# A change to a kernel

A Trainium2 kernel in Tile. Each change is traced through the code before it is run; then its result is given, and at the end why.

## The inputs

From the reference program:

~~~python
D_MODEL = 1024
BATCH = 1
SEQ = 512
DEPTH = 1
HEAD_DIM = 64
N_HEADS_FOX = 8
N_HEADS_DIL = 8
D_FOX = N_HEADS_FOX * HEAD_DIM
D_DIL = N_HEADS_DIL * HEAD_DIM
D_MIX = D_FOX + D_DIL
D_PROJ = 3 * D_FOX + 3 * D_DIL + N_HEADS_FOX
DIL_PATTERNS = ((128, 1), (512, 4), (2048, 16))
BLOCK = 128
ROPE_THETA = 10000.0
N_GROUPS = 4
EXPERTS_PER_GROUP = 8
N_EXPERTS = N_GROUPS * EXPERTS_PER_GROUP
TOP_K_INNER = 2
D_EXPERT = 512
EPS = 1e-6
NEG = -1e30
FORGET_BIAS_INIT = 3.0
kernel_name = "hymba_fox_dilated_hmoe_block"
_drawn_inputs = setup_inputs
def setup_inputs(seed: int = 0) -> dict:
    key = jax.random.key(seed)
    ks = jax.random.split(key, 20)
    f32 = jnp.float32
    def nrm(k, shape, scale):
        return jax.random.normal(k, shape, f32) * scale
    def gain(k, shape):
        return 1.0 + 0.02 * jax.random.normal(k, shape, f32)
    return {
        "x": jax.random.normal(ks[0], (BATCH, SEQ, D_MODEL), f32),
        "norm_mix": gain(ks[1], (DEPTH, D_MODEL)),
        "w_in": nrm(ks[2], (DEPTH, D_MODEL, D_PROJ), D_MODEL ** -0.5),
        "b_forget": FORGET_BIAS_INIT + 0.1 * jax.random.normal(ks[3], (DEPTH, N_HEADS_FOX), f32),
        "q_norm_fox": gain(ks[4], (DEPTH, HEAD_DIM)),
        "k_norm_fox": gain(ks[5], (DEPTH, HEAD_DIM)),
        "q_norm_dil": gain(ks[6], (DEPTH, HEAD_DIM)),
        "k_norm_dil": gain(ks[7], (DEPTH, HEAD_DIM)),
        "out_norm_fox": gain(ks[8], (DEPTH, D_FOX)),
        "out_norm_dil": gain(ks[9], (DEPTH, D_DIL)),
        "w_out": nrm(ks[10], (DEPTH, D_MIX, D_MODEL), D_MIX ** -0.5),
        "norm_ffn": gain(ks[11], (DEPTH, D_MODEL)),
        "w_router_group": nrm(ks[12], (DEPTH, D_MODEL, N_GROUPS), D_MODEL ** -0.5),
        "b_router_group": nrm(ks[13], (DEPTH, N_GROUPS), 0.01),
        "w_router_expert": nrm(ks[14], (DEPTH, N_GROUPS, D_MODEL, EXPERTS_PER_GROUP), D_MODEL ** -0.5),
        "b_router_expert": nrm(ks[15], (DEPTH, N_GROUPS, EXPERTS_PER_GROUP), 0.01),
        "w_gate": nrm(ks[16], (DEPTH, N_EXPERTS, D_MODEL, D_EXPERT), D_MODEL ** -0.5),
        "w_up": nrm(ks[17], (DEPTH, N_EXPERTS, D_MODEL, D_EXPERT), D_MODEL ** -0.5),
        "w_down": nrm(ks[18], (DEPTH, N_EXPERTS, D_EXPERT, D_MODEL), D_EXPERT ** -0.5),
    }
def setup_inputs(seed=0):
    import zlib
    import numpy as np
    out = dict(_drawn_inputs(seed))
    spreads = {}
    factors = {'q_norm_fox': 10.724,
     'k_norm_fox': 3.373,
     'q_norm_dil': 3.165,
     'k_norm_dil': 3.597,
     'out_norm_dil': 9.021,
     'b_router_group': 29.127,
     'b_router_expert': 25.109,
     'out_norm_fox': 7.506,
     'norm_ffn': 5.72}
    for name, (base, spread) in spreads.items():
        noise = np.random.default_rng([zlib.crc32(name.encode()), seed]).standard_normal(out[name].shape)
        drawn = base * np.exp(spread * noise) if base else spread * noise
        out[name] = __import__('jax').numpy.asarray(drawn.astype(out[name].dtype))
    for name, factor in factors.items():
        out[name] = (out[name] * factor).astype(out[name].dtype)
    return out
~~~

## The kernel

This version passes the check below. Parts that the changes do not touch are left out, as marked.

~~~python
import math
from contextlib import ExitStack
import numpy as np
import concourse.bass as bass
import concourse.tile as tile
from concourse import mybir
from concourse.masks import make_identity
F32 = mybir.dt.float32
F32R = mybir.dt.float32r
BF16 = mybir.dt.bfloat16
FP16 = mybir.dt.float16
I32 = mybir.dt.int32
AF = mybir.ActivationFunctionType
OP = mybir.AluOpType
AX = mybir.AxisListType
PSUM = bass.MemoryType.PSUM
# ... lines 17 to 19 left out
FIRST = SEQ[0]
# ... lines 21 to 23 left out
PRM = dict(
    lag=[11, 12, 9, 5, 2, 2, 2, 0],
    steps=[(16, "q"), (19, "s0"), (19, "n0"), (21, "s1"), (21, "t0"), (22, "s2"), (22, "n1"), (22, "n2"),
        (24, "s3"), (24, "t1"), (25, "n3"), (26, "t2"), (28, "t3"), (30, "v"), (38, "m")],
    steps2=[(16, "q"), (18, "s0"), (19, "n0"), (21, "s1"), (22, "t0"), (22, "s2"), (22, "n1"), (23, "s3"),
        (24, "t1"), (24, "n2"), (25, "n3"), (26, "t2"), (28, "t3"), (30, "v"), (31, "m")],
    steps3=[(16, "q"), (19, "s0"), (19, "n0"), (20, "s1"), (21, "s2"), (21, "t0"), (21, "s3"), (23, "n1"),
        (24, "n2"), (24, "t1"), (25, "n3"), (25, "t2"), (26, "t3"), (27, "v"), (31, "m")],
    sw=[6, 9, 13, 13],
    bl=[14, 25, 23, 25],
    fg=[31, 62, 82],
    wo=[[115, 118, 114, 115], [126, 131, 127, 135], [135, 141, 141, 144], [145, 145, 146, 145]],
    rv=[[4, 0, 0], [4, 0, 1], [4, 0, 2], [4, 0, 3], [5, 0, 0], [5, 0, 1], [5, 0, 2], [7, 0, 1]],
    g=[5, 10, 7, 12, 6, 1, 1],
# ... lines 38 to 47 stand in the diff
def block(ctx, tc, A, out):
    nc = tc.nc
    v, act, pool, pe = nc.vector, nc.scalar, nc.gpsimd, nc.tensor
    ctx.enter_context(tc.manual_schedule())
    def spool(name, side, bufs=1):
        return tc.tile_pool(name=name, bufs=bufs, side=side, reuse_waits="tile")
# ... lines 54 to 58 left out
    pj = ctx.enter_context(tc.tile_pool(name="pj", bufs=2, space=PSUM))
    psS = ctx.enter_context(tc.tile_pool(name="psS", bufs=2, space=PSUM))
    psT = ctx.enter_context(tc.tile_pool(name="psT", bufs=2, space=PSUM))
    psO = ctx.enter_context(tc.tile_pool(name="psO", bufs=1, space=PSUM))
    psM = ctx.enter_context(tc.tile_pool(name="psM", bufs=1, space=PSUM))
    def pt_tile():
        return psT.tile([128, 4, 128], F32, name="pt")
    def warm(n):
        t = pt_tile()
        for j in range(n):
            pe.transpose(t[:, j % 4, :], ident, ident)
    ident = cp.tile([128, 128], F32, name="ident")
    make_identity(nc, ident)
# ... lines 72 to 75 left out
    colx = ks[:, 76:84]
# ... lines 77 to 80 left out
    hx = cp.tile([128, 4, 1024], F32, name="hx")
    xr = A["x"][0].rearrange("(i p) d -> p i d", p=128)
    xT = A["xt"].rearrange("(k p) t -> p k t", p=128)
    dmask = ap.tile([128, 512], F32, name="dmask", tag="bias1", bufs=1)
    cmask = ap.tile([128, 128], F32, name="cmask", bufs=1)
    ut = ap.tile([128, 512], F32, name="ut", tag="z", bufs=6)
    rope_t = ap.tile([128, 2, 2, 4, 64], F32, name="rope_t", tag="bias3", bufs=1)
    def bcast(a, n=128):
        return bass.AP(tensor=a.tensor, offset=a.offset, ap=[[0, n]] + list(a.ap))
    X = {}
# ... lines 91 to 98 left out
    def split_piece(p, j):
        n = ncol(p)
        at = SPLIT_AT[state["w"] % 6 if p != FIRST else 6 + j]
        return [t[:, a:a + 2 * n].rearrange("p (a c) -> p a c", a=2) for t, a in at]
    SPLIT_AT = [((wsu, 0), (wsu, 768)), ((wsu, 1536), (wsu, 2304)), ((wsa, 0), (wsa, 768)), ((wsa, 1536), (wsa, 2304)),
# ... lines 104 to 108 left out
    def load_w(p, parts=(0, 1, 2, 3), cut=(0, 2)):
# ... lines 110 to 113 left out
        for j in parts:
# ... lines 115 to 117 left out
            for lo, hi in zip(cut, cut[1:]):
                nc.sync.dma_start(w[j][:, lo:hi], src[:, lo:hi])
                yield
    def split_w(p, j, a=0, b=2):
# ... lines 122 to 125 left out
        raw, (hi, lo) = RW[p, j], W[p][j]
        act.activation(hi[:, a:b], raw[:, a:b], AF.Copy)
        v.tensor_sub(lo[:, a:b], raw[:, a:b], hi[:, a:b])
# ... lines 129 to 134 left out
    def load_xt(j):
        if j < 3:
            XR[j] = ap.tile([128, 2, 512], F32, name="xraw", tag=("PT0", "PT1", "bias3")[j], bufs=1)
        else:
            XR[j] = qkb[:, 1].rearrange("p (a b) d -> p a (b d)", a=2)
        cut = (0, 1, 2) if j == 0 else (0, 2)
        for lo, hi in zip(cut, cut[1:]):
            nc.sync.dma_start(XR[j][:, lo:hi], xT[:, 2 * j + lo:2 * j + hi, :])
            yield
    def split_x(j, cs=(0, 1)):
        if not X:
            X["h"] = ex.tile([128, 8, 512], F32R, name="xh")
            X["l"] = ex.tile([128, 8, 512], F32R, name="xl")
        xh, xl = X["h"], X["l"]
        for c in cs:
            k = 2 * j + c
            g = colv[:, k:k + 1]
            act.activation(xh[:, k, :], XR[j][:, c, :], AF.Copy, scale=g)
            v.scalar_tensor_tensor(xl[:, k, :], XR[j][:, c, :], g, xh[:, k, :], op0=OP.mult, op1=OP.subtract)
    def x_stat(i):
        scr = ap.tile([128, 1024], F32, name="scr", tag=("PT0", "PT1")[i % 2], bufs=1)
        act.activation(scr, hx[:, i, :], AF.Square, scale=1.0 / 32.0, accum_out=ms[:, i:i + 1])
    def x_rstd():
        pool.tensor_scalar(epsr, ms, EPS, None, op0=OP.add)
        pool.tensor_tensor(r_x, epsr, mhalf[:, 0:4], op=OP.pow)
        pool.tensor_scalar(epsr, epsr, EPS, None, op0=OP.mult)
    def load_rope():
        r = []
        for s in range(2):
            cs = ap.tile([128, 512], F32, name="cs", tag="z", bufs=6)
            nc.sync.dma_start(cs[:, :256], A["kt"][:, 256 * s:256 * s + 256])
            r.append(cs)
        gt = ap.tile([128, 512], F32, name="gains", tag="z", bufs=6)
        nc.sync.dma_start(gt[:, :K_GAIN], A["gains"])
        return r + [gt[:, :K_GAIN].rearrange("p (a s d) -> p a s d", a=2, s=2)]
    def prep_rope(r):
        for s in range(2):
            for a in range(2):
                pool.tensor_mul(rope_t[:, a, s], r[s][:, :256].rearrange("p (i d) -> p i d", d=64),
                                r[2][:, a, s].unsqueeze(1).to_broadcast([128, 4, 64]))
        for s in range(2):
            pool.tensor_scalar(rope_t[:, 1, s], rope_t[:, 1, s], -0.125, None, op0=OP.mult)
# ... lines 177 to 180 left out
    qkb = ex.tile([128, 2, 4, 256], F32, name="qkb")
    qks = ex.tile([128, 4, 512], F32R, name="qks")
# ... lines 183 to 185 left out
    def ip_mm(p, i, ks_):
        n = ncol(p)
        xh, xl = X["h"], X["l"]
# ... lines 189 to 195 left out
    def ip_half(p, i, half, mid):
        if half == 0 and (p, i) not in PJ:
            PJ[p, i] = pj.tile([128, 512], F32, name="pjt")
        ip_mm(p, i, range(4 * half, 4 * half + 2))
        mid()
        ip_mm(p, i, range(4 * half + 2, 4 * half + 4))
# ... lines 202 to 205 left out
    def ip_evac(p, i):
# ... lines 207 to 210 left out
        sq = ap.tile([128, 256], F32, name="sq", bufs=1)
# ... lines 212 to 239 left out
    def tr_qk(p):
        QT[p] = []
        for a in range(2):
# ... lines 243 to 245 left out
            hi, lo = (qks[:, 2 * a + x] for x in range(2))
# ... lines 247 to 256 left out
    def forget():
# ... lines 258 to 261 left out
        act.activation(e, a, AF.Exp, scale=-1.0)
# ... lines 263 to 276 left out
        v.scalar_tensor_tensor(b, b, -2.0, a, op0=OP.mult, op1=OP.add)
        yield
    def forget2():
# ... lines 280 to 282 left out
        csb = ap.tile([8, 512], F32, name="csb", tag="z", bufs=6)
# ... lines 284 to 286 left out
    def bias_load(p, i):
        n = 128 * (i + 1)
        b = ap.tile([128, 2, n], F32, name=f"bias{i}", bufs=(2, 1, 1, 1)[i])
        BI[p, i] = b
        nc.sync.dma_start(b, bcast(cscr[2 * p:2 * p + 2, :n]))
        pool.tensor_add(b[:, :, n - 128:n], b[:, :, n - 128:n], cmask.unsqueeze(1).to_broadcast([128, 2, 128]))
    Z, PT, SQ = {}, {}, {}
    rg = cp.tile([128, 2, 4], F32, name="rg")
    MH, ML = {}, {}
    for p in range(8):
        if p == 0:
            mhl = [ex.tile([128, 2, 4, 2, 128], F32R, name=f"mhl0{c}") for c in "ab"]
        elif p == 4:
            mhl = [ex.tile([128, 4, 4, 2, 128], F32R, name="mhl1")]
        MH[p], ML[p] = ([t[:, :, p % 4, j] for t in mhl] for j in range(2))
    def s_mm(p, i):
# ... lines 303 to 305 left out
        for h in range(2):
            d = slice(64 * h, 64 * h + 64)
            t = slice(128 * i, 128 * i + 128)
            for q, k in ((qh, kh), (qh, kl), (ql, kh)):
                pe.matmul(pss[h][:, :n], q[d, t], k[d, :n], start=(k is kh and q is qh), stop=(q is ql))
        sm = ap.tile([128, 3, 2], F32, name="sm", bufs=6)
        for h in range(2):
            z = ap.tile([128, 512], F32, name="z", bufs=6)
            bias = BI[p, i][:, h, :] if p < 4 else dmask[:, 384 - 128 * i:512]
            nm, l = sm[:, 0, h:h + 1], sm[:, 1, h:h + 1]
            v.tensor_tensor_reduce(out=z[:, :n], in0=pss[h][:, :n], in1=bias, scale=1.0, scalar=3e38,
                                   op0=OP.add, op1=OP.min, accum_out=nm)
            act.activation(z[:, :n], z[:, :n], AF.Exp, bias=nm, scale=-1.0, accum_out=l)
            Z[p, i, h] = (z, sm)
    def norm(p, i):
# ... lines 321 to 323 left out
        for h in range(2):
            z = Z[p, i, h][0]
            v.tensor_scalar(z[:, :n], z[:, :n], sm[:, 2, h:h + 1], None, op0=OP.mult)
    def p_tr(p, i):
        if i == 0:
            PT[p] = [ap.tile([128, 4, 512], F32, name=f"PT{h}", bufs=1) for h in range(2)]
        for h in range(2):
            t = pt_tile()
            z = Z.pop((p, i, h))[0]
            for j in range(i + 1):
                pe.transpose(t[:, j, :], z[:, 128 * j:128 * j + 128], ident)
            v.tensor_copy(PT[p][h][:, :i + 1, 128 * i:128 * i + 128], t[:, :i + 1, :])
    def pv(p):
# ... lines 337 to 344 left out
        for j, (hi, lo) in enumerate(zip(MH[p], ML[p])):
            ot = o4[:, m * j:m * j + m]
            act.activation(hi, ot, AF.Copy, scale=g)
            v.scalar_tensor_tensor(lo, ot, g, hi, op0=OP.mult, op1=OP.subtract)
        if p % 4 == 0:
            SQ[p // 4] = ap.tile([128, 512], F32, name="osum", bufs=1)
            act.activation(SQ[p // 4], o, AF.Square)
        else:
            sq = ap.tile([128, 512], F32, name="osq", tag="z", bufs=6)
            act.activation(sq, o, AF.Square)
            pool.tensor_add(SQ[p // 4], SQ[p // 4], sq)
    def ssq_mm(p):
# ... lines 357 to 359 left out
        sq = SQ.pop(g)
        m = psM.tile([128, 512], F32, name="pm")
        for i in range(4):
            pe.matmul(m[:, i:i + 1], sq[:, 128 * i:128 * i + 128], ones1, start=True, stop=True)
        v.tensor_scalar(rg[:, g], m[:, :4], 1.0 / 512.0, EPS, op0=OP.mult, op1=OP.add)
# ... lines 365 to 368 left out
    ORAW = ((3072, 3584, 0, 512), (1024, 1536, 2048, 2560))
    OUTS = [[(t, at + 1024 * k, at + 1024 * k + 512) for k, (t, at) in enumerate(x)]
            for x in ([(wsu, 0)] * 4, [(wsa, 0)] * 4, [(wsb, 0)] * 2 + [(wsu, 0)] * 2, [(wsa, 0)] * 4)]
    def load_wo(s, k):
        g, n = OPS[s]
        at = ORAW[s % 2][k]
        nc.sync.dma_start(wr[:, at:at + 1024].rearrange("p (k d) -> p k d", k=2),
                       w_out[:, 4 * g + k:4 * g + k + 2, 512 * n:512 * n + 512])
    def split_wo(s, k):
        i, (t, h, l) = ORAW[s % 2][k], OUTS[s][k]
        raw, hi, lo = wr[:, i:i + 512], t[:, h:h + 512], t[:, l:l + 512]
        act.activation(hi, raw, AF.Copy)
        v.tensor_sub(lo, raw, hi)
        WO[s, k] = (hi, lo)
# ... lines 383 to 395 left out
    def op_ev(s, i, ps, cut=(0, 512)):
        g, n = OPS[s]
        for lo, hi in zip(cut, cut[1:]):
            ns = slice(512 * n + lo, 512 * n + hi)
            v.scalar_tensor_tensor(hx[:, i, ns], ps[:, lo:hi], rg[:, g, i:i + 1], hx[:, i, ns], op0=OP.mult, op1=OP.add)
    at = {}
    LAG = PRM["lag"]
    def put(h, f, *a, front=False):
        x = at.setdefault(h, [])
        x.insert(0 if front else len(x), (f, a))
    def do(h):
        for f, a in at.pop(h, []):
            f(*a)
    for s, p in enumerate(SEQ):
        b = 8 * s
        if s + 1 < 8:
            q = SEQ[s + 1]
            if s:
                for k in range(4):
                    put(2 * b + PRM["sw"][k], split_w, q, k, front=True)
            if s + 2 < 8:
                put(2 * b + 17, lambda q=SEQ[s + 2]: list(load_w(q)))
        b2 = 2 * b + LAG[s]
        for o, k in PRM["steps" if s < 4 else "steps2" if s < 7 else "steps3"]:
            f = dict(q=(tr_qk, p), v=(pv, p), m=(ssq_mm, p), s=(s_mm, p), n=(norm, p), t=(p_tr, p))[k[0]]
            put(b2 + o, *f, *(int(i) for i in k[1:]))
        if 0 <= p < 3:
            for i in range(4):
                put(b2 + PRM["bl"][i], bias_load, p + 1, i)
    fg = forget()
    for n in range(12):
# ... lines 427 to 433 stand in the diff
    def load_x():
        for n, w in (("h", (("w_gate", 3), ("w_up", 0))), ("l", (("w_up", 1), ("w_up", 2)))):
            n = "x" + n
            X[n] = ex.tile([128, 4096], F32, name="slot" + n, tag=n)
            for h in range(2):
                load_part(X[n], h, *w[h])
    def load_q(n, w, c):
        X[n] = ex.tile([128, 2048], F32, name="slot" + n, tag=n)
        load_part(X[n], 0, w, c)
    put(PRM["lx"], load_x)
    put(PRM["lq"][0], load_q, "qkb", "w_up", 3)
    put(PRM["lq"][1], load_q, "qks", "w_down", 0)
    for i in range(4):
        put(PRM["fg"][2], bias_load, 0, i)
    for g in range(4):
        for k in range(4):
            put(PRM["wo"][g][k], split_wo, g, k)
    for n, (g, k) in zip(PRM["lw"], [(g, k) for g in range(4) for k in (0, 2)]):
        put(n, load_wo, g, k)
    nc.sync.dma_start(ks, A["ks"])
    for j in range(4):
        for _ in zip(load_xt(j), load_w(FIRST, (j,), (0, 1, 2) if j == 0 else (0, 2))):
            pass
    warm(PRM["warm"][2])
    act.activation(kg, ones1, AF.Copy)
    CS = load_rope()
    for i in range(4):
        nc.sync.dma_start(hx[:, i, :], xr[:, i, :])
    for i in range(4):
        PJ[FIRST, i] = (pj if i < 2 else psS).tile([128, 512], F32, name="pjt" if i < 2 else "ps_s")
    for j in range(4):
# ... lines 465 to 469 left out
        list(load_w(SEQ[1], (j,)))
    load_tabs()
    v.tensor_mul(kg, colv[:, 24:25], colv[:, 25:26])
    v.tensor_scalar(kg, kg, -0.125, None, op0=OP.mult)
# ... lines 474 to 479 left out
    for j in range(4):
        split_w(SEQ[1], j)
        for i in PRM["fv"][j]:
# ... lines 483 to 485 left out
    fe = list(reversed(EB))
# ... lines 487 to 512 left out
    assert not at, at
    moe(ctx, tc, A, out, locals())
def moe(ctx, tc, A, out, G):
    nc = tc.nc
    v, act, pool, pe = nc.vector, nc.scalar, nc.gpsimd, nc.tensor
    hx, ident, mhalf, bcast, spool, pt_tile, warm, colv, colx, rb = (
# ... lines 519 to 561 stand in the diff
    pool.iota(pidx, pattern=[[0, 1]], base=0, channel_multiplier=1, **IMP)
    slt = me.tile([128, 128], BF16, name="slt")
    pool.tensor_scalar(slt, io, pidx, None, op0=OP.is_gt)
    one = me.tile([128, 128], BF16, name="one")
    pool.memset(one, 1.0)
# ... lines 567 to 577 stand in the diff
        sq = ms2[:, i]
        scr = me.tile([128, 512], F32, name="scr", tag="sg")
        for c in range(1 + n):
            m = 512 // (1 + n)
            at = 512 * n + m * c
            act.activation(scr[:, m * c:m * c + m], hx[:, i, at:at + m], AF.Square, scale=1.0 / 32.0,
                           accum_out=sq[:, n + c:n + c + 1])
        t = pt_tile()
        for k in range(4):
            pe.transpose(t[:, k, :], hx[:, i, 512 * n + 128 * k:512 * n + 128 * k + 128], ident)
        if n:
# ... lines 589 to 595 stand in the diff
    def route_logit(i, n, hT):
        pl = psM.tile([128, 512], F32, name="pm")
        for k in range(4):
            pe.matmul(pl[:, :36], hT[:, k, :], wrt[:, 4 * n + k, :], start=(k == 0), stop=(k == 3))
        if n == 0:
            v.tensor_copy(L[:, i, :], pl[:, :36])
            return
        r = ms2[:, i, 3:4]
        v.scalar_tensor_tensor(L[:, i, :], L[:, i, :], r, rb, op0=OP.mult, op1=OP.add)
        v.scalar_tensor_tensor(L[:, i, :], pl[:, :36], r, L[:, i, :], op0=OP.mult, op1=OP.add)
    def tmp(n, *shape, dt=F32, tag=None):
        return me.tile([128] + list(shape), dt, name=n, tag=tag or n)
    def bc(a, *shape):
        return a.to_broadcast([128] + list(shape))
    mg, fp = tmp("mg", 4, 1), tmp("fp", 4, 1)
    t4 = pen = tmp("t4", 4, 4)
    rt = me.tile([128, 4, 96], F32, name="rt", tag="ohs")
# ... lines 613 to 615 left out
    mb = tmp("mb", 4, 32, dt=BF16)
    def top2(i):
        zg, ze = L[:, i, 0:4], L[:, i, 4:36]
        r = fp[:, i]
        v.tensor_reduce(mg[:, i], zg, axis=AX.X, op=OP.max)
        yield
        v.scalar_tensor_tensor(t4[:, i], zg, mg[:, i], rev[:, :4], op0=OP.is_ge, op1=OP.mult)
        yield
        v.tensor_reduce(r, t4[:, i], axis=AX.X, op=OP.max)
        yield
        v.tensor_scalar(pen[:, i], rev[:, :4], r, -BIG, op0=OP.not_equal, op1=OP.mult)
        yield
        v.tensor_tensor(zm[:, i, :32].rearrange("p (g e) -> p g e", e=8), ze.rearrange("p (g e) -> p g e", e=8),
                        pen[:, i].unsqueeze(2).to_broadcast([128, 4, 8]), op=OP.add)
# ... lines 630 to 644 left out
    op_mm, op_ev, UNITS, pend = (G[k] for k in ("op_mm", "op_ev", "UNITS", "pend"))
# ... lines 646 to 653 left out
    code = tmp("code", 4, 32)
    PR = {}
    def ranks(tiles):
        pr = PR[tiles[0]] = psO.tile([128, 4, 128], F32, name="po")
        for i in tiles:
            for j in range(i + 1):
# ... lines 660 to 695 stand in the diff
        for i in range(4):
            for j in range(3):
                c = g3[:, j, i, 0:1]
                c = bass.AP(tensor=c.tensor, offset=c.offset, ap=[list(c.ap[0]), [2 + 2 * q, 2], [1, 2]])
                pe.matmul(p[:, 0:4], OHB[q][:, i, :], c, start=(i == 0 and j == 0), stop=(i == 3 and j == 2))
        ID[q] = me.tile([128, 3], F32, name="idf", bufs=3)
        v.tensor_copy(ID[q], p[:, 0:3])
        v.tensor_copy(ID[q][64:128, 2:3], p[64:128, 3:4])
    def x_first(ks, tiles):
# ... lines 705 to 716 stand in the diff
            x, t, g = XT[0][:, k, :], FT[k // 4][:, k % 4, :], colx[:, k:k + 1]
            if k % 2:
# ... lines 719 to 734 stand in the diff
        v.tensor_scalar(at, offs, ID[q][:, 1:2], None, op0=OP.add)
        v.tensor_tensor(OH[q][:, :512].rearrange("p (i t) -> p i t", t=128), at.unsqueeze(2).to_broadcast([128, 4, 128]),
                        io.unsqueeze(1).to_broadcast([128, 4, 128]), op=OP.is_equal)
    def early():
        G["st_wp"].close()
        nonlocal units
        sp = ctx.enter_context(spool("sp", "right"))
        r0 = sp.tile([128, 4096], F32, name="slotr0")
        r6 = ctx.enter_context(spool("sl2", "left")).tile([128, 2048], F32, name="slotr6")
        r5, r1 = (G["ex"].tile([128, 4096], F32, name="slot" + n, tag=n) for n in ("mhl1", "wr"))
        r4 = [G["ex"].tile([128, 2048], F32, name="slot" + n, tag=n) for n in ("mhl0a", "mhl0b")]
        G["m2_"] = ctx.enter_context(spool("m2", "right"))
# ... lines 747 to 754 stand in the diff
    route_u(*UNITS[8])
# ... lines 756 to 764 stand in the diff
        if u == 14:
# ... lines 766 to 774 stand in the diff
    FT = [x.tile([128, 4, 128], F32, name=n) for x, n in ((pj, "pjt"), (psS, "ps_s"))]
    run(gen[1:2])
    ranks([0, 1])
    code_of(0, 2)
    pick_a(0, 0, 2)
# ... lines 780 to 782 left out
    for t in FT:
        pe.matmul(t, zero, one.unsqueeze(1).to_broadcast([128, 4, 128]), start=True, stop=False)
    x_first(range(xr[0]), (0, 1))
    run(gen[2:3], PRM["g"][4])
    route_b()
    x_first(range(xr[0], 8), (0, 1))
    run(gen[2:], 9 - PRM["g"][4])
# ... lines 790 to 807 stand in the diff
        v.tensor_sub(t4, L[:, :, 0:4], bc(mg, 4, 4))
        v.tensor_sub(e12, m2, m1)
        v.tensor_sub(z, z, bc(m1, 4, 32))
        act.activation(t4, t4, AF.Exp)
        act.activation(e12, e12, AF.Exp)
        act.activation(z, z, AF.Exp)
        v.reduce_sum(sg_, t4, axis=AX.X)
        v.scalar_tensor_tensor(e12, e12, 1.0, sg_, op0=OP.add, op1=OP.mult)
# ... lines 816 to 819 left out
        v.tensor_copy(g3[:, 0], gr)
        v.tensor_sub(t, gr, g3[:, 0])
        v.tensor_copy(g3[:, 1], t)
        v.tensor_sub(g3[:, 2], t, g3[:, 1])
    def mm_in(q, u, fill=()):
        p = psS.tile([128, 512], F32, name="ps_s")
        for k in range(8):
            for e in range(2):
                pe.matmul(p[64 * e:64 * e + 64, :], XT[q][:, k, 64 * e:64 * e + 64], rows(q, u, e, k),
# ... lines 829 to 850 stand in the diff
        for n in ns:
            DN[q, n] = pj.tile([128, 512], F32, name="pjt")
        for k in range(4):
            for n in ns:
                for e in range(2):
                    pe.matmul(DN[q, n][64 * e:64 * e + 64, :], HT[q][:, k, 64 * e:64 * e + 64],
                              rows(q, 2, e, k)[:, 512 * n:512 * n + 512], start=(k == 0), stop=(k == 3))
            if 1 in ns and k % 2:
                load()
                load()
    def y_pair(q):
        return [me.tile([128, 512], F32R, name=f"y{c}", tag=f"y{c}") for c in "hl"]
    def ev_down(q, n):
        yh, yl = YH[q, n] = y_pair(q)
        p = DN.pop((q, n))
        g = ID[q][:, 2:3]
        act.activation(yh, p, AF.Copy, scale=g)
        v.scalar_tensor_tensor(yl, p, g, yh, op0=OP.mult, op1=OP.subtract)
    OV = {}
    def over_prep():
# ... lines 871 to 873 left out
        te, ca, cb = tmp("te", 32), tmp("ca", 32), tmp("cb", 32)
        v.tensor_scalar(te, p[:, :32], 64.0, None, op0=OP.is_gt)
        for j in range(1, 4):
            v.scalar_tensor_tensor(te, p[:, :32], 64.0 + 128.0 * j, te, op0=OP.is_gt, op1=OP.add)
        cur, nxt = te, ca
        for d in (1, 2, 4, 8, 16):
            pool.tensor_copy(nxt[:, :d], cur[:, :d])
            pool.tensor_add(nxt[:, d:], cur[:, d:], cur[:, :32 - d])
            cur, nxt = nxt, (cb if nxt is ca else ca)
        pool.tensor_sub(te, cur, te)
        c2 = me.tile([128, 4, 32], F32, name="c2", tag="L")
        pool.tensor_scalar(nxt, te, 128.0, -64.0, op0=OP.mult, op1=OP.add)
        pool.tensor_add(c2, code, nxt.unsqueeze(1).to_broadcast([128, 4, 32]))
        nt = me.tile([128, 1], I32, name="nt")
        pool.tensor_copy(nt, cur[:, 31:32])
        gi = tmp("gi", 1)
        pool.memset(gi, 0.0)
        OV.update(lo=te, hi=cur, scr=nxt, c2=c2, gi=gi, nt=nt)
    def over_loop():
        lo, hi, a, c2, gi = (OV[k] for k in ("lo", "hi", "scr", "c2", "gi"))
# ... lines 894 to 900 stand in the diff
            v.reduce_sum(ef, a, axis=AX.X)
            v.tensor_copy(ei, ef)
            e = nc.sync.value_load(ei[0:1, 0:1], min_val=0, max_val=31)
            W = []
            for j, w in enumerate((wg, wu, wd)):
                d, f = 4096 // w.shape[2] // 2, w.shape[2]
# ... lines 907 to 913 stand in the diff
            t1 = me.tile([128, 4, 32], F32, name="t1", tag="yh")
            eb = eo.unsqueeze(1).to_broadcast([128, 4, 32])
            v.tensor_mul(t1, c2, eb)
            v.reduce_sum(sel, t1, axis=AX.X)
# ... lines 918 to 934 stand in the diff
            gl = me.tile([128, 512], F32, name="sg")
            for u in range(2):
                p = psS.tile([128, 512], F32, name="ps_s")
# ... lines 938 to 946 stand in the diff
                p = pj.tile([128, 512], F32, name="pjt")
                yh, yl = YH[Q, n] = y_pair(Q)
                for k in range(4):
                    pe.matmul(p, HT[Q][:, k, :], W[2][k][:, 512 * n:512 * n + 512], start=(k == 0), stop=(k == 3))
                act.activation(yh, p, AF.Copy, scale=idf[:, 2:3])
                v.scalar_tensor_tensor(yl, p, idf[:, 2:3], yh, op0=OP.mult, op1=OP.subtract)
                for i in range(4):
                    comb(Q, n, i, True)
            v.tensor_scalar(gi, gi, 1.0, None, op0=OP.add)
    def comb(q, n, i, store=False):
        yh, yl = YH[q, n]
        ns = slice(512 * n, 512 * n + 512)
# ... lines 959 to 961 left out
            p = psO.tile([128, 512], F32, name="po") if i in (0, 2) else psM.tile([128, 512], F32, name="pm")
        oh = OH[q][:, 128 * i:128 * i + 128]
        pe.matmul(p, oh, yh, start=True, stop=False)
        pe.matmul(p, oh, yl, start=False, stop=True)
        v.tensor_add(hx[:, i, ns], hx[:, i, ns], p)
# ... lines 967 to 973 stand in the diff
                for e in range(2):
                    pe.matmul(p[64 * e:64 * e + 64, :hi - lo], HT[q][:, k, 64 * e:64 * e + 64],
                              rows(q, 2, e, k)[:, lo:hi], start=(k == 0), stop=(k == 3))
            return p
        yy = {}
        def ev(q, lo, hi, p):
# ... lines 980 to 986 stand in the diff
            v.scalar_tensor_tensor(y[1], p[:, :n], g, y[0], op0=OP.mult, op1=OP.subtract)
            return y
        y = ev(*seg[0], down(*seg[0]))
        for c, (q, lo, hi) in enumerate(seg):
            n, ns = hi - lo, slice(lo, hi)
            if c + 1 < len(seg):
                nxt = down(*seg[c + 1])
            os = []
            for j in range(2):
                o = psS.tile([128, 512], F32, name="ps_s") if j else psM.tile([128, 512], F32, name="pm")
                o = o[:, :2 * n].rearrange("p (i n) -> p i n", n=n)
                for i in range(2):
                    for x in y:
                        t = 256 * j + 128 * i
                        pe.matmul(o[:, i], OH[q][:, t:t + 128], x, start=(x is y[0]), stop=(x is y[1]))
                os.append(o)
            if c + 1 < len(seg):
# ... lines 1004 to 1045 stand in the diff
            combs(q, 0)
            ev_down(q, 1)
            if q == 1:
                over_prep()
    finish()
    over_loop()
def host(x, norm_mix, w_in, b_forget, q_norm_fox, k_norm_fox, q_norm_dil, k_norm_dil, out_norm_fox, out_norm_dil,
         w_out, norm_ffn, w_router_group, b_router_group, w_router_expert, b_router_expert, w_gate, w_up, w_down):
# ... lines 1054 to 1060 left out
    rope = rope.reshape(2, 4, 128, 64).transpose(2, 0, 1, 3).reshape(128, 512)
# ... lines 1062 to 1069 left out
    def cols(a):
        return a.reshape(-1, 128).T
    def rows(a):
        return np.broadcast_to(a.reshape(1, -1), (128, a.size))
    pad = np.zeros((128, 6), f)
    sw = [g[0][np.r_[0:64, 32:64, 0:32]] for g in (q_norm_dil, k_norm_dil)]
# ... lines 1076 to 1082 stand in the diff
        idx = [np.arange(b + 512 * t, b + 512 * t + 128) for t in range(3)]
        if j == 0:
            idx.append(np.arange(3072, 3080))
        wq.append(w_in[0][:, np.concatenate(idx)].reshape(8, 128, -1).transpose(1, 0, 2).reshape(128, -1))
    wr = np.concatenate([w_router_group[0], w_router_expert[0].transpose(1, 0, 2).reshape(1024, 32)], 1)
    return dict(x=ca(x), xt=ca(x[0].T), wq=ca(np.concatenate(wq, 1)), ks=ca(ks), kt=kt, gains=ca(np.concatenate([rows(sw[0]), rows(sw[1])], 1)),
                w_out=ca(w_out), norm_ffn=ca(norm_ffn), wrt=ca(wr.reshape(8, 128, 36).transpose(1, 0, 2).reshape(128, 288)),
                w_gate=ca(w_gate), w_up=ca(w_up), w_down=ca(w_down))
def kernel(**inputs):
# ... lines 1092 to 1096 left out
    A = {k: nc.dram_tensor(f"in_{k}_dram", a.shape, mybir.dt.from_np(a.dtype), kind="ExternalInput").ap()
         for k, a in arrays.items()}
    out = nc.dram_tensor("out_0_dram", (1, 512, 1024), F32, kind="ExternalOutput").ap()
# ... lines 1100 to 1103 left out
~~~

## The check

Each version is built for the chip and then run in the instruction-level simulator with its race detector on. The run must end, and the outputs must be finite and agree with the reference within bounds. A version can fail by a data race, a semaphore race, a deadlock, NaN or inf, wrong values, a read of memory that it has not written, or a refusal by the build. The simulator fills memory that was never written with NaN and refuses most reads of bytes that still belong to an earlier tile. Tile gives a tile its slot at its first write; tiles of one tag take their slots in the order in which the code first writes them, while other ready work may be reordered; a deadlock over slots is found when the kernel is built. The race detector takes semaphore waits and drains, with what follows from them, as order. Queue order serves between TensorE's matmuls and transposes, except in the row-tile case below; on another engine it does not order a compute instruction's write after an earlier compute instruction's read, whatever the distance. It also counts as data races, when nothing orders them, two engines on one PSUM bank and 32-partition quadrant, reads included; two matmuls from different row tiles of one tiling mode into one bank and quadrant; and two Pool instructions in which different Q7 cores both read or both write the same 16 partitions, the cores being counted from each operand's start partition. A wait on an engine's compute instruction covers its earlier compute instructions. Most reads of SBUF or PSUM bytes last written under another tensor's name are refused, padding included.

## Change 1, to the kernel above

~~~diff
--- before.py
+++ after.py
@@ -38,10 +38,9 @@
     warm=[1, 9, 16],
     xr=[3, 4, 0],
     lw=[96, 109, 111, 111, 119, 116, 133, 137],
-    cut=[[256, 512, 768], [256, 512, 768, 896]],
+    cut=[256, 512, 768, 896],
     lx=133,
     fv=[[0, 1], [2], [3], []],
-    sh=[14, 13],
     iq=1,
     lq=[127, 134],
 )
@@ -427,7 +426,7 @@
         put(PRM["fg"][0] + 2 * n, next, fg, None)
     put(PRM["fg"][1], forget2)
     def part_of(w, c):
-        return w[0][c % 2].rearrange("(p k) f -> p (k f)", p=128)[:, 2048 * (c // 2):2048 * (c // 2) + 2048]
+        return w[0][c % 2].rearrange("(h p k) f -> h p (k f)", h=2, p=128)[c // 2]
     def load_part(t, h, w, c):
         nc.sync.dma_start(t[:, 2048 * h:2048 * h + 2048], part_of(A[w], c))
     put(113, lambda: [load_part(slot_x, h, "w_gate", h) for h in range(2)])
@@ -519,43 +518,42 @@
         G[k] for k in ("hx", "ident", "mhalf", "bcast", "spool", "pt_tile", "warm", "colv", "colx", "rb"))
     pj, psS, psT, psO, psM, split_wo, OPS = (G[k] for k in ("pj", "psS", "psT", "psO", "psM", "split_wo", "OPS"))
     out = out[0]
-    NS = 21
+    NS = 22
     NP = 16
+    GONE = 1000
     G["st_ap"].close()
     me = ctx.enter_context(spool("me", "left"))
     wg, wu, wd = A["w_gate"][0], A["w_up"][0], A["w_down"][0]
     state = dict(n=0)
-    MO = [(q, u) for q in range(NP - 2) for u in range(3)] + [(q, u) for q in (NP - 2, NP - 1) for u in range(2)]
-    MO += [(NP - 2, 2), (NP - 1, 2)]
+    MO = [(q, u) for q in range(NP) for u in range(3)]
     AT = {x: m for m, x in enumerate(MO)}
-    CUT = {NP - 2 + j: [0] + PRM["cut"][j] + [1024] for j in range(2)}
+    CUT = [0] + PRM["cut"] + [1024]
     def place(m, c):
         n = 4 * m + c
-        return G["spare"] if n == 2 else units[(n - (n > 2)) % NS]
+        return units[n % NS]
     def src(m, c):
         q, u = MO[m]
-        return (wg, wu, wd)[u][2 * q + c % 2].rearrange("(p k) f -> p (k f)", p=128)[:, 2048 * (c // 2):2048 * (c // 2) + 2048]
+        return (wg, wu, wd)[u][2 * q + c % 2].rearrange("(h p k) f -> h p (k f)", h=2, p=128)[c // 2]
     def rows(q, u, e, k):
         f, n = (1024, 2) if u == 2 else (512, 4)
         return place(AT[q, u], 2 * (k // n) + e)[:, f * (k % n):f * (k % n) + f]
     def load():
         m, c = divmod(state["n"], 4)
         state["n"] += 1
-        if m < 3 * NP - 2:
+        if m < 3 * NP - 1:
             nc.sync.dma_start(place(m, c), src(m, c))
         elif m < 3 * NP and c == 3:
-            cut = CUT[MO[m][0]]
-            for lo, hi in zip(cut, cut[1:]):
+            for lo, hi in zip(CUT, CUT[1:]):
                 for k in range(4):
                     nc.sync.dma_start(*(t.rearrange("p (k f) -> p k f", k=2)[:, :, lo:hi] for t in (place(m, k), src(m, k))))
-    wrt = me.tile([128, 8, 36], F32, name="wrt", tag="ohn")
+    wrt = me.tile([128, 8, 36], F32, name="wrt")
     nc.sync.dma_start(wrt, A["wrt"].rearrange("p (k e) -> p k e", e=36))
     pool.tensor_mul(wrt, wrt, colv[:, 8:16].unsqueeze(2).to_broadcast([128, 8, 36]))
     IMP = dict(allow_small_or_imprecise_dtypes=True)
     io = me.tile([128, 128], F32, name="io")
     pool.iota(io, pattern=[[1, 128]], base=1, channel_multiplier=0, **IMP)
     offs = me.tile([128, 4], F32, name="offs")
-    pool.iota(offs, pattern=[[-128, 4]], base=0, channel_multiplier=0, **IMP)
+    pool.iota(offs, pattern=[[-128, 4]], base=GONE + 1, channel_multiplier=0, **IMP)
     rev = me.tile([128, 32], F32, name="rev")
     pool.iota(rev, pattern=[[-1, 32]], base=32, channel_multiplier=0, **IMP)
     pidx = me.tile([128, 1], F32, name="pidx")
@@ -567,11 +565,11 @@
     zero = me.tile([128, 128], BF16, name="zero")
     pool.memset(zero, 0.0)
     sl = ctx.enter_context(spool("sl", "left"))
-    H = [sl.tile([128, 2, 2, 8, 128], FP16, name="ha"), None]
-    G["spare"] = sl.tile([128, 2048], F32, name="slots", tag="hb")
+    xg = sl.tile([128, 1024], F32, name="xg")
+    pool.memset(xg, 0.0)
+    spare = sl.tile([128, 2048], F32, name="slots")
+    hd = nc.dram_tensor("h_scratch", (512, 1024), F32).ap()
     lslots = [sl.tile([128, 4096], F32, name=f"slot{j}") for j in range(1)]
-    rbig, colg = (me.tile([128, n], F32, name=c) for c, n in (("rbig", 4), ("colg", 8)))
-    pool.tensor_scalar(colg, colx, 1.0 / 1024.0, None, op0=OP.mult)
     L = me.tile([128, 4, 36], F32, name="L")
     ms2 = me.tile([128, 4, 4], F32, name="ms2")
     def route_half(i, n):
@@ -589,7 +587,7 @@
             pool.tensor_tensor(sq[:, 0:1], sq[:, 0:1], sq[:, 1:2], op=OP.add)
             pool.tensor_scalar(sq[:, 2:3], sq[:, 2:3], sq[:, 0:1], EPS, op0=OP.add, op1=OP.add)
             pool.tensor_tensor(sq[:, 3:4], sq[:, 2:3], mhalf[:, 0:1], op=OP.pow)
-            pool.tensor_scalar(rbig[:, i:i + 1], sq[:, 3:4], 1024.0, None, op0=OP.mult)
+            nc.sync.dma_start(hd[128 * i:128 * i + 128], hx[:, i, :])
         hT = me.tile([128, 4, 128], F32, name="hT", tag=("yh", "yl")[n])
         act.activation(hT, t, AF.Copy)
         return hT
@@ -660,36 +658,23 @@
                 pe.matmul(pr[:, i, :32], slt if j == i else one, mb[:, j, :], start=(j == 0), stop=(j == i))
     def code_of(a, b):
         v.tensor_mul(code[:, a:b], mb[:, a:b], PR.pop(a)[:, a:b, :32])
-    OHN, OHH, OHB = {}, {}, {}
-    def pick_a(q, a=0, b=4, oh=OHH):
+    OHN, OHB = {}, {}
+    def pick_a(q, a=0, b=4):
+        oh = OHB if q else OHN
         if q not in oh:
-            oh[q] = me.tile([128, 4, 128], FP16 if oh is OHH else F32, name="ohh" if oh is OHH else "ohn")
+            oh[q] = me.tile([128, 4, 128], BF16, name="ohb", bufs=2) if q else me.tile([128, 4, 128], F32, name="ohn")
         v.tensor_tensor(oh[q][:, a:b].rearrange("p i (e s) -> p i e s", e=2),
                         code[:, a:b, 2 * q:2 * q + 2].unsqueeze(3).to_broadcast([128, b - a, 2, 64]),
                         io[:, :64].unsqueeze(1).unsqueeze(1).to_broadcast([128, b - a, 2, 64]), op=OP.is_equal)
-    def pick_h(q):
-        OHB[q] = me.tile([128, 4, 128], BF16, name="ohb")
-        if q:
-            act.activation(OHB[q], OHH[q], AF.Copy)
-        else:
-            act.activation(OHB[q][:, :2], OHH[q][:, :2], AF.Copy)
-            act.activation(OHB[q][:, 2:], OHN[q][:, 2:], AF.Copy)
+    def pick_h():
+        OHB[0] = me.tile([128, 4, 128], BF16, name="ohb", bufs=2)
+        act.activation(OHB[0], OHN[0], AF.Copy)
     XT = {}
     gr, g3 = tmp("gr", 4, 34), tmp("g3", 3, 4, 34, dt=BF16)
     gt = gr[:, :, 2:34]
-    pool.memset(gr[:, 0:2, 0:1], 1.0 / 1024.0)
-    pool.iota(gr[:, :, 1], pattern=[[128, 4]], base=1, channel_multiplier=1, **IMP)
-    def half(i, c):
-        return H[i // 2][:, c, i % 2]
-    def split_h(i, parts=(0, 1)):
-        if i == 2:
-            H[1] = sl.tile([128, 2, 2, 8, 128], FP16, name="hb", tag="hb")
-        h = hx[:, i, :].rearrange("p (c k) -> p k c", k=8)
-        hi, lo = (half(i, c) for c in range(2))
-        if 0 in parts:
-            act.activation(hi, h, AF.Copy, scale=rbig[:, i:i + 1])
-        if 1 in parts:
-            v.scalar_tensor_tensor(lo, h, rbig[:, i:i + 1], hi, op0=OP.mult, op1=OP.subtract)
+    pool.iota(gr[:, :, 1], pattern=[[128, 4]], base=-GONE, channel_multiplier=1, **IMP)
+    def part(h, k):
+        return h[:, 512 * (k // 4):512 * (k // 4) + 512].rearrange("p (c k) -> p k c", k=4)[:, k % 4]
     ID, GT, OH, HT, YH = {}, {}, {}, {}, {}
     def pick_g(q):
         p = psM.tile([128, 512], F32, name="pm")
@@ -705,12 +690,7 @@
         for k in ks:
             o = FT[k // 4][:, k % 4, :]
             for i in tiles:
-                if i < 2:
-                    for c in range(2):
-                        pe.matmul(o, half(i, c)[:, k, :], OHH[0][:, i, :], start=False, stop=False)
-                else:
-                    pe.matmul(o, hx[:, i, :].rearrange("p (c k) -> p k c", k=8)[:, k], OHN[0][:, i, :],
-                              start=False, stop=(k % 4 == 3 and i == 3))
+                pe.matmul(o, part(hx[:, i, :], k), OHN[0][:, i, :], start=False, stop=(k % 4 == 3 and i == 3))
     def x_first_ev():
         XT[0] = G["m2_"].tile([128, 8, 128], F32, name="xT")
         for k in range(8):
@@ -719,16 +699,20 @@
                 act.activation(x, t, AF.Copy, scale=g)
             else:
                 v.tensor_scalar(x, t, g, None, op0=OP.mult)
+    def rows_in(q):
+        at = me.tile([128, 1], F32, name="rat")
+        ix = me.tile([128, 1], I32, name="rix")
+        pool.tensor_scalar(at, ID[q][:, 1:2], float(GONE), None, op0=OP.add)
+        pool.tensor_copy(ix, at)
+        pool.indirect_dma_start(xg[:, :], None, hd[:, :], bass.IndirectOffsetOnAxis(ap=ix[:, :1], axis=0),
+                                bounds_check=511, oob_is_err=False)
     def x_rows(q, g):
         p = (psM.tile([128, 4, 128], F32, name="pm") if g else psO.tile([128, 4, 128], F32, name="po"))
         for k in range(4):
-            for i in range(4):
-                for c in range(2):
-                    pe.matmul(p[:, k, :], half(i, c)[:, 4 * g + k, :], OHH[q][:, i, :],
-                              start=(i == 0 and c == 0), stop=(i == 3 and c == 1))
+            pe.transpose(p[:, k, :], part(xg, 4 * g + k), ident)
         if g == 0:
             XT[q] = G["m2_"].tile([128, 8, 128], F32, name="xT")
-        v.tensor_mul(XT[q][:, 4 * g:4 * g + 4, :], p, colg[:, 4 * g:4 * g + 4].unsqueeze(2).to_broadcast([128, 4, 128]))
+        v.tensor_mul(XT[q][:, 4 * g:4 * g + 4, :], p, colx[:, 4 * g:4 * g + 4].unsqueeze(2).to_broadcast([128, 4, 128]))
     def oh_s(q):
         OH[q] = G["m2_"].tile([128, 1024], F32R, name="ohs", tag="xT") if q == NP - 1 else me.tile([128, 512], F32R, name="ohs")
         at = tmp("at", 4)
@@ -747,8 +731,8 @@
         sp = ctx.enter_context(spool("sp2", "right"))
         r7 = [sp.tile([128, 2048], F32, name=f"slotr7{c}") for c in "ab"]
         units = [t[:, 2048 * h:2048 * h + 2048] for t in [G["slot_x"], G["X"]["xh"], G["X"]["xl"]] + lslots + [r5, r1, r0] for h in range(2)]
-        units = units[:6] + [G["X"]["qkb"], G["X"]["qks"]] + units[6:12] + r4[:1] + units[12:] + [r6] + r4[1:] + r7
-        for n in [2] + list(range(9, NS + 1)):
+        units = units[:2] + [spare] + units[2:6] + [G["X"]["qkb"], G["X"]["qks"]] + units[6:12] + r4[:1] + units[12:] + [r6] + r4[1:] + r7
+        for n in [2] + list(range(9, NS)):
             state["n"] = n
             load()
     units = []
@@ -756,9 +740,6 @@
     for u in range(10, 16):
         y = pend.pop(0)
         op_ev(*y)
-        for i in range(2):
-            if u == PRM["sh"][i] + 1:
-                split_h(i, (1,))
         pend.append(op_mm(*UNITS[u], {1: [route_b] * len(due_b), 2: [lambda: route_u(*y[:2])]}))
         if u in (12, 13):
             run(gen[:1], PRM["g"][u - 12])
@@ -766,9 +747,6 @@
             run(gen[:1])
         if u in (14, 15):
             run(gen[1:2], PRM["g"][u - 12])
-        for i in range(2):
-            if u == PRM["sh"][i]:
-                split_h(i, (0,))
     xr = PRM["xr"]
     y = pend.pop(0)
     op_ev(*y, cut=(0, 256, 512))
@@ -790,18 +768,18 @@
     ranks([2])
     run(gen[3:], PRM["g"][5])
     code_of(2, 3)
-    pick_a(0, 2, 3, OHN)
-    pool.tensor_copy(gr[:, 2:4, 0:1], ms2[:, 2:4, 3:4])
+    pick_a(0, 2, 3)
+    pool.tensor_copy(gr[:, :, 0:1], ms2[:, :, 3:4])
     x_first(range(xr[1]), (2,))
     run(gen[3:])
     ranks([3])
     x_first(range(xr[1], 8), (2,))
     warm(xr[2])
     code_of(3, 4)
-    pick_a(0, 3, 4, OHN)
+    pick_a(0, 3, 4)
     x_first(range(8), (3,))
     x_first_ev()
-    pick_h(0)
+    pick_h()
     def gates():
         sg_, e12 = tmp("sg_", 4, 1), tmp("e12", 4, 1)
         z = zm[:, :, :32]
@@ -829,22 +807,19 @@
                           start=(k == 0), stop=(k == 7))
             if k % 4 == 3:
                 load()
-                if q or u or k < 7:
-                    load()
+                load()
             for j in range(k * len(fill) // 8, (k + 1) * len(fill) // 8):
                 fill[j]()
         if u == 0:
             GT[q] = me.tile([128, 512], F32, name="sg")
-            act.activation(GT[q], p, AF.Silu, scale=1.0 if q else ID[q][:, 0:1])
-        elif q:
-            v.tensor_mul(GT[q], GT[q], p)
+            act.activation(GT[q], p, AF.Silu, scale=ID[q][:, 0:1])
         else:
             v.scalar_tensor_tensor(GT[q], p, ID[q][:, 0:1], GT[q], op0=OP.mult, op1=OP.mult)
     def h_t(q):
         t = pt_tile()
         for k in range(4):
-            pe.transpose(t[:, k, :], GT[q].rearrange("p (c k) -> p k c", k=4)[:, k], ident)
-        HT[q] = me.tile([128, 4, 128], F32, name="hTt", tag="ohn" if q == NP - 2 else "sg")
+            pe.transpose(t[:, k, :], GT[q][:, 256 * (k // 2):256 * (k // 2) + 256].rearrange("p (c k) -> p k c", k=2)[:, k % 2], ident)
+        HT[q] = me.tile([128, 4, 128], F32, name="hTt", tag="sg")
         act.activation(HT[q], t, AF.Copy)
     DN = {}
     def mm_down(q, ns):
@@ -894,7 +869,7 @@
         trips = nc.values_load(OV["nt"][0:1, 0:1], min_val=0, max_val=15,
                                skip_runtime_bounds_check_because="no more than 15 experts can have over 64 of the 1024 choices, and the rows beyond the first 64 fill no more than 15 blocks of 128")
         ef, ei = tmp("ef", 1), me.tile([128, 1], I32, name="ei")
-        eo, ctg, sel = tmp("eo", 32), tmp("ctg", 4, 2), tmp("sel", 4, 1)
+        eo, ctg, sel = tmp("eo", 32), tmp("ctg", 4, 3), tmp("sel", 4, 1)
         Q = NP
         with tc.For_i(0, trips, 1):
             v.tensor_scalar(a, hi, gi, None, op0=OP.is_le)
@@ -907,7 +882,7 @@
                 t = [units[2 * j + h].rearrange("p (k f) -> p k f", f=f) for h in range(2)]
                 W.append([x[:, k] for x in t for k in range(d)])
                 for h in range(2):
-                    nc.sync.dma_start(t[h], w[bass.ds(e, 1)].rearrange("o (p k) f -> p (o k) f", p=128)[:, d * h:d * h + d])
+                    nc.sync.dma_start(t[h], w[bass.ds(e, 1)].rearrange("o (h p k) f -> h p (o k) f", h=2, p=128)[h])
             v.tensor_scalar(eo, lo, gi, None, op0=OP.is_le)
             v.tensor_sub(eo, eo, a)
             big = me.tile([128, 4, 128], F32, name="big", tag="sg")
@@ -918,17 +893,16 @@
             v.tensor_scalar(a[:, 0:1], gi, -128.0, None, op0=OP.mult)
             v.tensor_add(sel, sel, a[:, 0:1].unsqueeze(1).to_broadcast([128, 4, 1]))
             v.tensor_mul(t1, gt, eb)
-            v.reduce_sum(ctg[:, :, 1:2], t1, axis=AX.X)
-            v.tensor_copy(ctg[:, :, 0:1], gr[:, :, 1:2])
+            v.reduce_sum(ctg[:, :, 2:3], t1, axis=AX.X)
+            v.tensor_copy(ctg[:, :, 0:2], gr[:, :, 0:2])
             v.tensor_tensor(big, bc(sel, 4, 128), io.unsqueeze(1).to_broadcast([128, 4, 128]), op=OP.is_equal)
             p = psM.tile([128, 512], F32, name="pm")
             for i in range(4):
-                pe.matmul(p[:, :2], big[:, i, :], ctg[:, i, :], start=(i == 0), stop=(i == 3))
+                pe.matmul(p[:, :3], big[:, i, :], ctg[:, i, :], start=(i == 0), stop=(i == 3))
             idf = me.tile([128, 3], F32, name="idf", bufs=3)
-            v.tensor_copy(idf[:, 1:3], p[:, 0:2])
+            v.tensor_copy(idf, p[:, 0:3])
             ID[Q] = idf
-            OHH[Q] = me.tile([128, 4, 128], FP16, name="ohh")
-            act.activation(OHH[Q], big, AF.Copy)
+            rows_in(Q)
             x_rows(Q, 0)
             x_rows(Q, 1)
             oh_s(Q)
@@ -938,9 +912,9 @@
                 for k in range(8):
                     pe.matmul(p, XT[Q][:, k, :], W[u][k], start=(k == 0), stop=(k == 7))
                 if u == 0:
-                    act.activation(gl, p, AF.Silu)
+                    act.activation(gl, p, AF.Silu, scale=idf[:, 0:1])
                 else:
-                    v.tensor_mul(gl, gl, p)
+                    v.scalar_tensor_tensor(gl, p, idf[:, 0:1], gl, op0=OP.mult, op1=OP.mult)
             GT[Q] = gl
             h_t(Q)
             for n in range(2):
@@ -967,7 +941,7 @@
         if store:
             nc.sync.dma_start(out[128 * i:128 * i + 128, ns], hx[:, i, ns])
     def finish():
-        seg = [(q, lo, hi) for q in (NP - 2, NP - 1) for lo, hi in zip(CUT[q], CUT[q][1:])]
+        seg = [(NP - 1, lo, hi) for lo, hi in zip(CUT, CUT[1:])]
         def down(q, lo, hi):
             p = pj.tile([128, 512], F32, name="pjt")
             for k in range(4):
@@ -980,7 +954,7 @@
             n = hi - lo
             if lo in (0, 512):
                 yy["at"] = lo
-                yy["t"] = y_pair(q) if lo == 0 or q < NP - 1 else [me.tile([128, 512], F32R, name="yt", tag="ohn"), OH[q][:, 512:]]
+                yy["t"] = y_pair(q) if lo == 0 else [me.tile([128, 512], F32R, name="yt", tag="ohn"), OH[q][:, 512:]]
             y = [t[:, lo - yy["at"]:hi - yy["at"]] for t in yy["t"]]
             g = ID[q][:, 2:3]
             act.activation(y[0], p[:, :n], AF.Copy, scale=g)
@@ -1004,42 +978,39 @@
                 y = ev(*seg[c + 1], nxt)
             for j, o in enumerate(os):
                 v.tensor_add(hx[:, 2 * j:2 * j + 2, ns], hx[:, 2 * j:2 * j + 2, ns], o)
-                if q == NP - 1:
-                    nc.sync.dma_start(out[256 * j:256 * j + 256, ns].rearrange("(i p) n -> p i n", p=128),
-                                      hx[:, 2 * j:2 * j + 2, ns])
+                nc.sync.dma_start(out[256 * j:256 * j + 256, ns].rearrange("(i p) n -> p i n", p=128),
+                                  hx[:, 2 * j:2 * j + 2, ns])
     gates()
     def combs(q, n):
         for i in range(4):
             comb(q, n, i)
+    def pick(q):
+        pick_g(q)
+        if q:
+            rows_in(q)
+    pick_a(1)
     for q in range(NP):
-        fill = []
-        if q == 0:
-            fill = [lambda: None, lambda: pick_g(0), lambda: pick_h(1)]
-        elif q == 1:
-            fill = [lambda: None, lambda: combs(0, 0), lambda: ev_down(0, 1)]
-        if q < NP - 1:
-            pick_a(q + 1)
-            if q:
-                pick_h(q + 1)
-        mm_in(q, 0, fill)
-        if q == 0:
-            split_h(2)
-            split_h(3)
+        mm_in(q, 0, [lambda: None, lambda: pick(0), lambda: pick(1)] if q == 0 else
+              [lambda: None, lambda: combs(0, 0), lambda: ev_down(0, 1)] if q == 1 else [])
+        if q + 2 < NP:
+            pick_a(q + 2)
         mm_in(q, 1)
-        if q < NP - 1:
-            pick_g(q + 1)
-        if 0 < q < NP - 1:
+        if q + 2 < NP:
+            pick_g(q + 2)
+        if q:
             combs(q - 1, 1)
-        if q < NP - 1:
+        if q + 1 < NP:
             x_rows(q + 1, 0)
         h_t(q)
-        if q < NP - 1:
+        if q + 1 < NP:
             x_rows(q + 1, 1)
+        if q + 2 < NP:
+            rows_in(q + 2)
         oh_s(q)
         if q == 0:
             mm_down(q, (0, 1))
             ev_down(q, 0)
-        elif q < NP - 2:
+        elif q + 1 < NP:
             mm_down(q, (0,))
             ev_down(q, 0)
             mm_down(q, (1,))
@@ -1076,7 +1047,7 @@
     ks = np.concatenate([cols(norm_mix[0]), cols(norm_ffn[0]), cols(out_norm_fox[0]), cols(out_norm_dil[0]),
                          cols(np.tile(q_norm_fox[0], 2)), cols(np.tile(k_norm_fox[0], 2)), pad,
                          rows(b_forget[0]), rows(b_router_group[0]),
-                         rows(b_router_expert[0]), norm_ffn[0].reshape(128, 8)], 1)
+                         rows(b_router_expert[0]), norm_ffn[0].reshape(2, 128, 4).transpose(1, 0, 2).reshape(128, 8)], 1)
     wq = []
     for j, p in enumerate(SEQ):
         b = (0 if p < 4 else 1536) + 128 * (p % 4)
~~~

### Trace

1. The hunks in order.
- `PRM`: `cut` becomes one list, and `sh` goes.
- `part_of`: weight rows are viewed as `(h p k)`.
- `moe` head: `NS=22`, `GONE=1000`, plain `MO`, new `place`, `src`, `load`; `wrt` leaves tag `ohn`; `offs` base is 1001.
- `sl` pool: `H` goes; `xg` and the DRAM scratch `hd` come, and `spare` drops tag `hb`. `rbig` and `colg` go.
- `route_half`: a DMA from `hx[:, i, :]` to `hd`.
- `pick_a`, `pick_h`, `gr`, `part`: the one-hots become F32 `ohn` for q=0 and BF16 `ohb` (bufs=2) otherwise; the token column starts at -1000.
- `x_first`, `rows_in`, `x_rows`: F32 matmuls from `hx`; an indirect gather into `xg`; PE transposes.
- `early`: 22 units. The `split_h` calls go.
- `mm_in`, `h_t`: two loads always, SiLU scale from `ID`, new column view, `HT` always in tag `sg`.
- `over_loop`, `finish`, main loop: gather, three columns, `seg` for q=15 only, `pick` two ahead.
- `host`: `norm_ffn` is reshaped to (2,128,4).

2. Weight layout. `"(h p k) f -> h p (k f)"` gives row 512h+4p+k for gate/up (k=4, 4*512=2048). `part(h, k)` takes column 512*(k//4)+4c+k%4, so after the transpose partition c holds row 512g+4c+k%4. `norm_ffn[0].reshape(2, 128, 4).transpose(1, 0, 2)` puts the same index at `colx[c, 4g+k]`. For `w_down` the row is 256h+2p+k, and `h_t` takes 256*(k//2)+2c+k%2. All agree, including `rows`, which picks piece `2 * (k // n) + e`. `wrt` uses `colv`, whose layout is untouched.

3. Unit count. The base list is seven 4096-wide tiles, or 14 halves. The new list has 2+1+4+2+6+1+2+1+1+2 = 22 entries, equal to `NS`. Preloads: units 0,1 are slot_x (gate 0,1); 3,4 are xh (gate 3, up 0); 5,6 are xl (up 1,2); 7 is qkb (up 3); 8 is qks (down 0). `for n in [2] + list(range(9, NS))` loads 2 and 9..21, leaving `state["n"]` = 22.

4. Can a load overwrite a piece not yet read? At m=0, k=3, the loads are n=22,23 into units 0,1, the c=0,1 pieces just read; at k=7 units 2,3 are done too. In general m loads 4m+22.. into the units of 4m.. right after their reads. `mm_down` loads at k=1 and k=3 in its n=1 pass, after the n=0 pass. For the end, n=191 gives 169=4*42+1, so it occurs at m=42 (q=14, u=0), second load at k=3. It fills units 188..191 mod 22 = 12..15, whose former contents were n=166..169: m=41's c=2,3 and m=42's c=0,1. All four were read by then. n=188..190 issue nothing, because `c == 3` is required. `(15,2)` is therefore loaded before `finish`.

5. Token index. `gr[:, :, 1]` is 128i+p-1000, so a filled slot gives t-1000 and an empty one 0. The three-way BF16 split holds such integers exactly. `rows_in` adds 1000: 0..511 when filled, 1000 when empty, which `bounds_check=511, oob_is_err=False` skips. `oh_s`: 1001-128i+t-1000 = t+1-128i, matching `io` at 1..128. An empty slot gives 1001, 873, 745, 617, none in 1..128.

6. Do skipped rows read unwritten bytes? `pool.memset(xg, 0.0)` writes all of `xg` under its own name first; later skipped rows keep finite stale rows of `hx`. Their scale `ID[q][:, 0:1]` is 0, so SiLU gives 0 and the product with p*0 is 0. This closes as finite and zero.

7. Normalisation. For q≥1 XT is now the raw row times `colx`. The factor r comes from `gr[:, :, 0:1]`, copied from `ms2[:, :, 3:4]` for all four tiles, and is applied in the SiLU and in the product. The copy stands where tiles 2 and 3 were copied before, and `gates` then copies `gr` to `g3`. `over_loop` does the same with `scale=idf[:, 0:1]`, its `ctg` having columns r, t-1000, gate in the order `idf` expects.

8. `hd`: is the row final when stored, and is the gather ordered after it? The store stands after the `op_ev` calls of both halves of the row, whose writes to `hx` Tile tracks; `comb` adds to `hx` only later in program order, a WAR that Tile tracks. All four stores precede the first `rows_in` in program order. Tile's access history covers the DMA's DRAM operand; `hd[:, :]` as gather source overlaps every store. The passing kernel relies on such tracking for `out`, which `finish` and `over_loop` both write. Whether `cscr` is declared likewise is left out. The Trainium skill's DMA page says two DMAs need the first one's completion semaphore; Tile generates that wait. It also allows indirect DMA from GpSimd, which is the issuer here.

9. The Pool chain `rat` -> `rix` -> gather: the operands start at partition 0, so the two compute operations share cores, and the gather's read of `ix` is a tracked dependency. `xg` is single: `rows_in(q + 2)` stands after both `x_rows(q + 1, ·)`, so the next gather waits on finished transposes. rows_in(1) is issued in the q=0 fill, before x_rows(1,0).

10. Slots under manual order. `idf` has three: pick_g(q+2) in iteration q needs ID[q-1] free; its last reader is `ev_down(q-1,1)`, at the end of iteration q-1 (for q=1, in the fill, earlier than pick_g(3)). `ohb` has two: OHB[0], OHB[1], then pick_a(2) after both `pick` fills; in general pick_a(q+2) needs OHB[q], long read. `sg`: HT[q] waits for the GT transposes; GT[q+1] comes after `mm_down(q)`. q=14 now runs its down inside the loop, so HT[14] is free before GT[15]. In `over_loop` `big` is read by the p matmuls before `gl` is written.

11. `fill` with three entries runs at k=2, 5, 7, so ID[0] exists before the SiLU reads it. `yh`/`yl`: combs(14,1) runs in iteration 15, before `finish` takes a pair. `yt` in `ohn` follows OHN[0], whose last reader is `pick_h`. OH[15] in tag `xT` follows both `mm_in(15, ·)`.

12. PSUM. `x_rows` uses psO then psM, evacuated by VectorE under Tile's bank tracking; each tile has its own bank. The transposes use F32 input, ident and output. Their `first_mm` clears bits, not data, as the PSUM page of the Trainium skill states, so four in one bank do not disturb each other. In `x_first` the `zero` matmul opens the group, and only i=3, k%4==3 stops it.

13. Space: `ha` (8192 B), `ohh` (1024 B), `rbig` and `colg` go; `xg` (4096 B), a second `ohb` (1024 B), `wrt` (1152 B) and small columns come. The total falls. `over_loop` uses units 0..5, all 2048 wide and already consumed.

14. No printed line yields a failure. The riskiest new access is the gather of `hd` into `xg`. It closes by the memset of `xg`, the bound 511 against index 1000, and the tracked overlap of `hd[:, :]` with the four stores. What remains is the builder's handling of the indirect DMA, also inside the dynamic loop. The forecast is a pass.

Verdict before the run: it passes the check (chance of passing: 77 in 100).

### Result

The version passed the check. It also gave the right result on a Trainium2 chip.

## Why change 1 passed

A near version deadlocked:

~~~text
DeadlockException: Deadlock detected!
Tile ohn_3203 (needed by I-3204, InstTensorTensor from kernel.py::666) is waiting for a slot of tag 'ohn' (without tag= or offset=, a tile's tag is its name) of pool 'me' (bufs=1); all of that tag's slots are held by wrt_2940.
If the tiles on a line above must be live at the same time, raise bufs= for their tag or give some of them another tag.
  line 1071, in kernel: with tile.TileContext(nc) as tc, ExitStack() as ctx:
~~~

From that version to this one:

~~~diff
--- before.py
+++ after.py
@@ -547,5 +547,5 @@
                 for k in range(4):
                     nc.sync.dma_start(*(t.rearrange("p (k f) -> p k f", k=2)[:, :, lo:hi] for t in (place(m, k), src(m, k))))
-    wrt = me.tile([128, 8, 36], F32, name="wrt", tag="ohn")
+    wrt = me.tile([128, 8, 36], F32, name="wrt")
     nc.sync.dma_start(wrt, A["wrt"].rearrange("p (k e) -> p k e", e=36))
     pool.tensor_mul(wrt, wrt, colv[:, 8:16].unsqueeze(2).to_broadcast([128, 8, 36]))
~~~

The place closest to breaking is the first write of `ohn`. Change 1 moves it earlier: `pick_a(0, 0, 2)` now writes `name="ohn"` for q=0, because `oh = OHB if q else OHN`. After that call still come `run(gen[2:3], PRM["g"][4])` and `route_b()`. `route_logit` reads `wrt[:, 4 * n + k, :]`; that these later calls reach it is likely, since the bodies of `route_b` and `gen` are left out.

The near version kept `wrt` under `tag="ohn"`, in a pool with bufs=1. Its message says `ohn_3203`, needed by an InstTensorTensor, waits for a slot held by `wrt_2940`. The only `v.tensor_tensor` on `ohn` is in `pick_a`. The rule, from the message: a tile waits while all slots of its tag are held. With the order fixed by `tc.manual_schedule()`, the release of `wrt` would come after the write that waits for it. The near version was refused while building, so it has no chip run.

`wrt = me.tile([128, 8, 36], F32, name="wrt")` gives `wrt` a tag of its own. In the kernel before the change, the early `pick_a(0, 0, 2)` wrote `ohh`, and `ohn` was first written by `pick_a(0, 2, 3, OHN)`, after `route_b()`.

The trace in hindsight. No step decided the case: step 1 lists that `wrt` leaves tag `ohn`, step 13 only counts its 1152 B, and step 10 goes through `idf`, `ohb` and `sg` but not `ohn` against `wrt`. Step 4 is false for q=0: "in its n=1 pass, after the n=0 pass". There `mm_down(q, (0, 1))` runs both n inside each k; the loads at k=1 still follow the reads of pieces 0 and 1. The other counts hold: 22 units, n=191 at m=42, fills at k=2, 5, 7. Step 8's tracking of `hd` rested on Tile's behaviour, as step 14's remaining doubt about the gather did; the simulator and chip runs gave right results with both.

To carry over. When a change makes a tile's first write earlier, check each tile sharing its tag: with one slot and the order fixed by `tc.manual_schedule()`, no reader of the earlier tile may wait for that write or for work written after it on its engine.
